# A change to a kernel

A Trainium2 kernel in raw Bass. Each change is traced through the code before it is run; then its result is given, and at the end why.

## The inputs

From the reference program:

~~~python
D_MODEL = 1024
BATCH = 1
SEQ = 512
DEPTH = 1
DEC_BATCH = 8
DEC_SEQ = 1
PAST_LEN = 2048
PAGE_SIZE = 128
HEAD_DIM = 64
MIX_WIDTH = D_MODEL
SGU_GROUPS = (MIX_WIDTH // 2) // HEAD_DIM
ATT_HEADS = (MIX_WIDTH // 2) // HEAD_DIM
SGU_WIDTH = SGU_GROUPS * HEAD_DIM
ATT_WIDTH = ATT_HEADS * HEAD_DIM
PROJ_COLS = 2 * SGU_WIDTH + 3 * ATT_WIDTH
CHUNK = 128
BLOCK = 128
DILATED_PATTERNS = ((128, 1), (512, 4), (2048, 16))
MAX_WINDOW = 2048
ROPE_THETA = 10000.0
N_EXPERT_GROUPS = 4
EXPERTS_PER_GROUP = 8
N_EXPERTS = N_EXPERT_GROUPS * EXPERTS_PER_GROUP
EXPERT_TOP_K = 2
D_EXPERT = 128
EPS = 1e-6
kernel_name = "hybrid_sgu_dilated_attn_hmoe_step"
_drawn_inputs = setup_inputs
def setup_inputs(seed: int = 0) -> dict:
    key = jax.random.key(seed)
    ks = jax.random.split(key, 20)
    f32 = jnp.float32
    nrm = lambda k, shape, scale: jax.random.normal(k, shape, f32) * scale
    buf = min(MAX_WINDOW, PAST_LEN)
    return {
        "x_prompt": nrm(ks[0], (BATCH, SEQ, D_MODEL), 1.0),
        "x_sample": nrm(ks[1], (DEC_BATCH, DEC_SEQ, D_MODEL), 1.0),
        "cache_win_k": nrm(ks[2], (DEPTH, DEC_BATCH, buf, ATT_HEADS, HEAD_DIM), 1.0),
        "cache_win_v": nrm(ks[3], (DEPTH, DEC_BATCH, buf, ATT_HEADS, HEAD_DIM), 1.0),
        "ln1_g": 1.0 + nrm(ks[4], (DEPTH, D_MODEL), 0.02),
        "w_in": nrm(ks[5], (DEPTH, D_MODEL, PROJ_COLS), D_MODEL ** -0.5),
        "sgu_norm_g": 1.0 + nrm(ks[6], (DEPTH, SGU_GROUPS, HEAD_DIM), 0.02),
        "sgu_w": nrm(ks[7], (DEPTH, SGU_GROUPS, CHUNK, CHUNK), CHUNK ** -0.5),
        "sgu_b": 1.0 + nrm(ks[8], (DEPTH, SGU_GROUPS, CHUNK), 0.02),
        "w_out": nrm(ks[9], (DEPTH, MIX_WIDTH, D_MODEL), MIX_WIDTH ** -0.5),
        "ln2_g": 1.0 + nrm(ks[10], (DEPTH, D_MODEL), 0.02),
        "w_router_group": nrm(ks[11], (DEPTH, D_MODEL, N_EXPERT_GROUPS), D_MODEL ** -0.5),
        "b_router_group": nrm(ks[12], (DEPTH, N_EXPERT_GROUPS), 0.01),
        "w_router_expert": nrm(ks[13], (DEPTH, D_MODEL, N_EXPERTS), D_MODEL ** -0.5),
        "b_router_expert": nrm(ks[14], (DEPTH, N_EXPERTS), 0.01),
        "w_gate": nrm(ks[15], (DEPTH, N_EXPERTS, D_MODEL, D_EXPERT), D_MODEL ** -0.5),
        "w_up": nrm(ks[16], (DEPTH, N_EXPERTS, D_MODEL, D_EXPERT), D_MODEL ** -0.5),
        "w_down": nrm(ks[17], (DEPTH, N_EXPERTS, D_EXPERT, D_MODEL), D_EXPERT ** -0.5),
        "lnf_g": 1.0 + nrm(ks[18], (D_MODEL,), 0.02),
    }
def setup_inputs(seed=0):
    import zlib
    import numpy as np
    out = dict(_drawn_inputs(seed))
    spreads = {}
    factors = {'sgu_norm_g': 2.786, 'ln2_g': 2.704, 'b_router_expert': 5.683, 'lnf_g': 2.908}
    for name, (base, spread) in spreads.items():
        noise = np.random.default_rng([zlib.crc32(name.encode()), seed]).standard_normal(out[name].shape)
        drawn = base * np.exp(spread * noise) if base else spread * noise
        out[name] = __import__('jax').numpy.asarray(drawn.astype(out[name].dtype))
    for name, factor in factors.items():
        out[name] = (out[name] * factor).astype(out[name].dtype)
    return out
~~~

## The kernel

This version passes the check below. Parts that the changes do not touch are left out, as marked.

~~~python
from contextlib import ExitStack
import numpy as np
import concourse.bass as bass
from concourse import mybir
F32 = mybir.dt.float32
I32 = mybir.dt.int32
F16 = mybir.dt.float16
ALU = mybir.AluOpType
ACT = mybir.ActivationFunctionType
AX = mybir.AxisListType.X
P = 128
D = 1024
KD = D // P
SEQ = 512
NS = 8
NT = SEQ // P + 1
HEADS, HD = 8, 64
W = HEADS * HD
PAST = 2048
DILATIONS = (1, 4, 16)
NPAT = len(DILATIONS)
NG, EPG = 4, 8
NE = NG * EPG
# ... lines 24 to 30 left out
EPS = 1e-6
SCALE = HD ** -0.5
NEG = -1e30
H_UP, W_UP = 16.0, 64.0
# ... lines 35 to 45 left out
C_GCODE = C_M100 + EPG
# ... lines 47 to 52 left out
def rows_of(t):
    return P if t < NT - 1 else NS
def constants():
# ... lines 56 to 76 left out
    c[:, C_GCODE:C_GCODE + NT * NG] = np.tile(np.arange(NG) - 100, NT)
# ... lines 78 to 97 left out
UNIT = {u: n for n, u in enumerate(UNITS)}
# ... lines 99 to 104 left out
TURNS = [("h", 2 * t + c) for t in range(NT) for c in range(2)]
# ... lines 106 to 108 left out
TURN_BANK = [n % 2 for n in range(TURNS.index(("sgu", 0)))] + [1] * (NT - 1)
TURN_BANK += [n % 2 for n in range(len(TURNS) - len(TURN_BANK))]
TURN = {u: n for n, u in enumerate(TURNS)}
# ... lines 112 to 117 left out
TWOS = [(i, c) for i in range(4) for c in range(HEADS // 2)]
# ... lines 119 to 121 left out
for _b, _rest in enumerate(([("u", 0)], [("u", 1)], [("u", 2)], [("u", 3.0)], [("u", 3.5), ("mix", 0), ("mix", 1)],
                            [("mix", 2), ("mix", 3), ("u", 4.0)], [("u", 4.5)], [])):
    FILL += [("pv", _b, part) for part in range(NPAT)]
    for _kind, _t in _rest:
        FILL += [(_kind, int(_t), part) for part in range(1 if _kind == "mix" else KD)
# ... lines 127 to 129 left out
def finished_in(n):
    return [(kind, t) for kind, t, part in fill_of(n) if kind == "mix" or kind != "pv" and part == KD - 1]
# ... lines 132 to 139 left out
def build(nc, x_prompt, x_sample, cache_k, cache_v, ln1_g, w_in, sgu_g, sgu_wt, sgu_w, sgu_bt, sgu_b,
          w_out, ln2_g, w_router, b_router, w_gate, w_up, w_down, lnf_g, const,
          y_prompt, y_sample, k_prompt, v_prompt, k_sample, v_sample, sgu_v_sample):
    h2_dram = nc.dram_tensor("h2_rows", (ROWS, D), F32, kind="Internal").ap()
    q_dram = nc.dram_tensor("sample_q", (NS, W), F32, kind="Internal").ap()
    y2_dram = nc.dram_tensor("expert_rows", (2 * ROWS, D), F32, kind="Internal").ap()
    with ExitStack() as ctx:
        def sb(name, shape, dt=F32):
            return ctx.enter_context(nc.sbuf_tensor(name, shape, dt))
        def sem(name):
            return ctx.enter_context(nc.semaphore(name))
        x = sb("x", [P, NT, D])
        hflat = sb("tokens_split", [P, KD * (SEQ + NS)])
        wflat = sb("weights_split", [P, 2 * KD * W])
        mid = sb("middle", [P, 4096 + 3072 + KD * P + 512])
        gain = sb("gain", [P, D])
        big = sb("big", [P, 4 * 6144])
        ident = sb("ident", [P, P])
        ones = sb("ones", [P, P], F16)
        half_consts = sb("half_consts", [P, 2, P], F16)
        ltri = sb("ltri", [P, P])
        iota = sb("iota", [P, TOTAL])
# ... lines 162 to 167 stand in the diff
        stat = sb("stat", [P, 72])
        epsc = sb("epsc", [P, 1])
        flag = sb("flag", [P, 1], I32)
        def cut(base, at, *shape):
            n = int(np.prod(shape))
            v = base[:, at:at + n]
            if len(shape) == 2:
                return v.rearrange("p (a b) -> p a b", a=shape[0])
# ... lines 176 to 179 left out
        h2T, gv = cut(mid, 7168, KD, P), mid[:, 8192:8704]
        before_h, iota_h = half_consts[:, 0, :], half_consts[:, 1, :]
        m100 = small[:, 0:EPG]
        gcode = small[:, EPG:EPG + NT * NG].rearrange("p (t g) -> p t g", t=NT)
        o = EPG + NT * NG
# ... lines 185 to 205 left out
        hbuf = cut(big, 15872, 2, D)
# ... lines 207 to 214 left out
        hT = hflat[:, :].bitcast(F16).rearrange("p (a k n) -> p a k n", a=2, k=KD)
        wg = wflat[:, :].bitcast(F16).rearrange("p (s a k n) -> p s a k n", s=2, a=2, k=KD)
# ... lines 217 to 222 left out
        places = [ew[:, slot] for slot in range(4)] + [once, sixth]
        yrow = cut(wflat, 6144, 2, D)
        xg = cut(hflat, 0, 2, D)
        xT = cut(hflat, 2048, 2, KD, P)
        s_sb = cut(att, 0, 2, 512)
        p_sb = cut(att, 1024, 2, 512)
        pt_sb = cut(att, 2048, 2, 512)
        qb = cut(att, 3072, 2, 512)
# ... lines 231 to 236 stand in the diff
        at = [0]
        def route(*shape):
            n = int(np.prod(shape))
            v = cut(att, at[0], *shape)
            at[0] += n
            return v
        onehot_p = route(NT * P).bitcast(F16).rearrange("p (a b) -> p a b", a=2 * NT)
# ... lines 244 to 248 left out
        L = route(NT, NG + NE)
        gmax, gsum, gp = route(NT), route(NT), route(NT)
        ge = route(NT, NG)
        gpick = route(NT, NG)
        gidx = route(NT)
        lmul = route(NT, NE)
# ... lines 255 to 261 left out
        O = route(NT * NE).bitcast(F16).rearrange("p (a e) -> p a e", a=2 * NT)
        OX = route(2 * NT, NE)
# ... lines 264 to 271 left out
        banks = [ctx.enter_context(nc.psum_tensor(f"bank{i}", [P, 512], F32)) for i in range(8)]
        acc, tp, sbk, ptb, ovb = banks[0:2], banks[2:4], banks[4:6], banks[6], banks[7]
        fin = ptb[:, 512 - 4 * NS:512]
        x_in = [sem(f"x_in{t}") for t in range(NT)]
        gain_in = sem("gain_in")
        ident_in, rope_in, mask_in, consts_in, gv_in, wt_in, wt_mask = [
            sem(n) for n in ("ident_in", "rope_in", "mask_in", "consts_in", "gv_in", "wt_in", "wt_masked")]
        w_loaded = [[sem(f"w_piece{i}_in_{place}") for i in range(PIECES)] for place in "ab"]
        kq_in = [sem(f"keys_and_q_in{i}") for i in range(2)]
        q_stored = sem("q_stored")
        v_in = [sem(f"v_in{i}") for i in range(2)]
        squares, h_ready = sem("squares"), sem("h_ready")
        tp_ready, tp_free_a, tp_free_d = sem("tp_ready"), sem("tp_free_scalar"), sem("tp_free_vector")
        turn_high, w_high, w_split, fin_high = sem("turn_high"), sem("w_high"), sem("w_split"), sem("fin_high")
        va_sum, va_root = sem("va_sum"), sem("va_root")
        acc_ready, free_d, free_a = sem("acc_ready"), sem("acc_free_vector"), sem("acc_free_scalar")
        q_ready, k_ready = sem("q_ready"), sem("k_ready")
        s_ready, masked_s, exp_done, p_scaled, p_turned, pt_copied, pv_done, att_high, att_low = [
            sem(n) for n in ("s_ready", "masked_s", "exp_done", "p_scaled", "p_turned", "pt_copied", "pv_done",
                             "att_high", "att_low")]
        ones_set, eps_set, rooted = sem("ones_set"), sem("eps_set"), sem("rooted")
        prods, sums = sem("prods"), sem("sums")
        self_s, st_ready, sall_ready, sexp, sp_ready, stb_ready, ptm_zeroed, ptm_ready, sample_pv, heads_masked, fin_ready, fin_copied, v_high, v_split = [
            sem(n) for n in ("self_s", "st_ready", "sall_ready", "sexp", "sp_ready", "stb_ready", "ptm_zeroed", "ptm_ready",
# ... lines 296 to 301 stand in the diff
        picks, ranks, onehots, tabs, tab_ready, flag_ready, cnt_ready = [
            sem(n) for n in ("picks", "ranks", "onehots", "tabs", "tab_ready", "flag_ready", "cnt_ready")]
        zeroed = sem("zeroed")
        gu_in = [sem(f"gate_up_in{i}") for i in range(SLOTS)]
        down_in = [sem(f"down_in{i}") for i in range(SLOTS)]
        gidx_copied, sidx_copied = sem("gidx_copied"), sem("sidx_copied")
        x_landed = [sem(f"x_landed{i}") for i in range(2)]
        y_landed = [sem(f"y_landed{i}") for i in range(2)]
        turned, xt_a, xt_d, gu_done, silu_done, hid_done, hid_turned, hid_copied, down_done, y_a, y_d = [
            sem(n) for n in ("turned", "x_copied_scalar", "x_copied_vector", "gate_up_done", "silu_done", "hid_done",
                             "hid_turned", "hid_copied", "down_done", "y_copied_scalar", "y_copied_vector")]
        out_k, out_v, out_s, y_out = sem("out_k"), sem("out_v"), sem("out_s"), sem("y_out")
        rows_in = [sem(f"rows_in{t}") for t in range(NT)]
        mixed, sq3, y_ready = sem("mixed"), sem("sq3"), sem("y_ready")
# ... lines 316 to 319 left out
        gate_v = [w[0].rearrange("e (p k) f -> p e (k f)", k=KD) for w in (w_gate, w_up)]
# ... lines 321 to 327 left out
        def left(eng, unit):
            scalar, count = evacuated(UNIT[unit])
            eng.wait_ge(free_a if scalar else free_d, count)
        def wait_turned_out(eng, unit):
            split, count = turned_out(TURN[unit])
            eng.wait_ge(tp_free_d if split else tp_free_a, count)
# ... lines 334 to 339 left out
        def _(sp):
            sp.dma_start(x[:, 0, :], xp[0]).then_inc(x_in[0], 16)
            sp.dma_start(x[:, 1, :], xp[1]).then_inc(x_in[1], 16)
            def load_w(n):
                if n == 4:
                    sp.wait_ge(self_s, 1)
                    sp.wait_ge(tp_ready, TURN[("k", NT - 2)] + 1)
                    sp.wait_ge(out_k, 32)
                elif n >= 1:
                    sp.wait_ge(w_split, PIECES * n)
                if n < 5:
                    at = GROUP_AT[W_ORDER[n]]
                    src = w_in_v[:, :, at:at + W]
                else:
                    src = w_out_v[:, :, (n - 5) * W:(n - 4) * W]
                for i, dst in enumerate(pieces(n)):
                    sp.dma_start(dst, src[:, 2 * i:2 * i + 2, :]).then_inc(w_loaded[n // 4][i], 16)
            def load_k(b):
                if b >= 2:
                    sp.wait_ge(prods, b - 1)
                for p_, dil in enumerate(DILATIONS):
                    src = cache_k[0, b, PAST - P * dil:PAST:dil].rearrange("j h d -> j (h d)")
                    sp.dma_start(kring[:, b % 2, p_, :], src).then_inc(kq_in[b % 2], 16)
            def load_q(b):
                sp.dma_start(qb[:, b % 2, :], q_dram[b].partition_broadcast(P)).then_inc(kq_in[b % 2], 16)
            def load_v(b):
                if b >= 2:
                    sp.wait_ge(v_split, b - 1)
                for p_, dil in enumerate(DILATIONS):
                    src = cache_v[0, b, PAST - P * dil:PAST:dil].rearrange("j h d -> j (h d)")
                    sp.dma_start(vr[:, b % 2, p_, :], src).then_inc(v_in[b % 2], 16)
# ... lines 371 to 374 left out
            sp.dma_start(cos[:, :, :], const[:, C_ROPE:C_ROPE + NT * HD].rearrange("p (t n) -> p t n", t=NT)).then_inc(rope_in, 16)
            sp.dma_start(sin[:, :, :], const[:, C_ROPE + NT * HD:C_LTRI].rearrange("p (t n) -> p t n", t=NT)).then_inc(rope_in, 16)
            load_k(0)
            load_w(1)
            load_k(1)
            sp.dma_start(gvb, sgu_g.partition_broadcast(P)).then_inc(gv_in, 16)
            sp.dma_start(mask, const[:, C_MASK:C_MASK + 4 * P]).then_inc(mask_in, 16)
# ... lines 382 to 388 stand in the diff
            sp.dma_start(b0[:, :], sgu_b.partition_broadcast(NS)).then_inc(consts_in, 16)
            load_w(2)
            sp.wait_ge(q_ready, NT)
            sp.dma_start(q_dram, qs[0:NS]).then_inc(q_stored, 16)
            sp.wait_ge(q_stored, 16)
            load_q(0)
            load_q(1)
# ... lines 396 to 424 left out
            sp.wait_ge(tp_ready, TURN[("sgu", NT - 1)] + 1)
# ... lines 426 to 428 left out
            sp.wait_ge(h2w[0], 16)
            whole(1)
            sp.wait_ge(out_v, 32)
            sp.wait_ge(h2w[1], 16)
# ... lines 433 to 436 left out
            for t in range(NT):
                sp.wait_ge(h2w[t], 16)
            sp.wait_ge(r_done, NT)
# ... lines 440 to 462 left out
            rows = big[:, 0:2 * NT * D].rearrange("p (t k n) -> p t k n", t=NT, k=2)
            for t in LAST_ORDER:
                n = rows_of(t)
                for k in range(2):
                    at = k * ROWS + t * P
                    sp.dma_start(rows[0:n, t, k], y2_dram[at:at + n, :]).then_inc(rows_in[t], 16)
            for i, t in enumerate(LAST_ORDER):
                sp.wait_ge(y_ready, i + 1)
                sp.dma_start(yp[t] if t < NT - 1 else ys, x[0:rows_of(t), t, :]).then_inc(y_out, 16)
            sp.wait_ge(y_out, 16 * NT)
        @block.gpsimd
        def _(pool):
            nc.gpsimd.memset(epsc[:], EPS).then_inc(eps_set, 1)
# ... lines 476 to 478 left out
            for b in range(NS):
# ... lines 480 to 486 left out
                nc.gpsimd.tensor_tensor(
                    prod[:, :, :], kring[:, b % 2],
                    qb[:, b % 2, :].unsqueeze(1).to_broadcast([P, NPAT, W]), ALU.mult).then_inc(prods, 1)
# ... lines 490 to 499 left out
            for t in range(NT):
                pool.wait_ge(h2_ready, t + 1)
                pool.dma_start(h2_dram[t * P:t * P + rows_of(t), :], h2n[0:rows_of(t), t % 2, :]).then_inc(h2w[t], 16)
# ... lines 503 to 505 left out
            for t in range(NT):
                pool.wait_ge(h2w[t], 16)
# ... lines 508 to 551 left out
        def _(act):
            act.dma_start(gain[:, :], ln1_g.partition_broadcast(P)).then_inc(gain_in, 16)
            act.dma_start(ident[:, :], const[:, C_IDENT:C_IDENT + P]).then_inc(ident_in, 16)
            def turn(unit, dst):
                n = TURN[unit]
                m = dst.shape[-1]
                act.wait_ge(tp_ready, n + 1)
                src = tp[TURN_BANK[n]][:, 0:4 * m].rearrange("p (c m) -> p c m", c=4)
                nc.scalar.activation(dst, src, ACT.Copy).then_inc(tp_free_a, 1)
            def turn_split(unit, dst):
                n = TURN[unit]
                m = dst.shape[-1]
                act.wait_ge(tp_ready, n + 1)
                src = tp[TURN_BANK[n]][:, 0:4 * m].rearrange("p (c m) -> p c m", c=4)
                nc.scalar.activation(dst, src, ACT.Copy, scale=H_UP).then_inc(turn_high, 1)
            def split_high(n, i):
# ... lines 568 to 570 left out
                nc.scalar.activation(wg[:, n % 2, 0, 2 * i:2 * i + 2, :], pieces(n)[i], ACT.Copy,
                                     scale=W_UP).then_inc(w_high, 1)
            def cols(t):
                return slice(t * P, t * P + rows_of(t))
            def root(sem_, count, v):
                act.wait_ge(sem_, count)
                nc.scalar.activation(v, v, ACT.Sqrt, bias=epsc[0:v.shape[0], :]).then_inc(rooted, 1)
            act.wait_ge(eps_set, 1)
            def square(t):
                act.wait_ge(x_in[t], 16)
                if t >= 2:
                    act.wait_ge(tp_ready, 2 * (t - 1))
                n = rows_of(t)
                nc.scalar.activation(hbuf[0:n, t % 2, :], x[0:n, t, :], ACT.Square, scale=D ** -0.5,
                                     accum_out=stat[0:n, t:t + 1]).then_inc(squares, 1)
# ... lines 586 to 606 left out
            def copy_unit(unit, dst):
                n = UNIT[unit]
                act.wait_ge(acc_ready, n + 1)
                nc.scalar.activation(dst, acc[n % 2][0:dst.shape[0], 0:W], ACT.Copy, scale=UNDO).then_inc(free_a, 1)
# ... lines 611 to 613 left out
            def va(t):
                n, rows = UNIT[("va", t)], rows_of(t)
# ... lines 616 to 620 left out
                nc.scalar.activation(sqt[0:rows], z, ACT.Square, scale=UNDO * HD ** -0.5).then_inc(free_a, 1)
                act.wait_ge(va_sum, t + 1)
                r8 = stat[0:rows, 48:56]
                nc.scalar.activation(r8, r8, ACT.Sqrt, bias=epsc[0:rows, :]).then_inc(va_root, 1)
# ... lines 625 to 628 left out
            def exps(n):
# ... lines 630 to 633 left out
                nc.scalar.activation(p_sb[:, n % 2, 0:width], s_sb[:, n % 2, 0:width], ACT.Exp, scale=-1.0,
                                     bias=negm[:, n:n + 1], accum_out=den[:, n:n + 1]).then_inc(exp_done, 1)
            def copy_pt(n):
                width = P * (TASKS[n][0] + 1)
                act.wait_ge(p_turned, n + 1)
                if n >= 2:
                    act.wait_ge(pv_done, n // 2)
                nc.scalar.activation(pt_sb[:, n % 2, 0:width], ptb[:, 0:width], ACT.Copy).then_inc(pt_copied, 1)
            def high_v(b):
# ... lines 643 to 645 left out
                if b >= 1:
                    act.wait_ge(sample_pv, b)
                nc.scalar.activation(vsplit[:, 0], vr[:, b % 2], ACT.Copy, scale=V_UP).then_inc(v_high, 1)
            def high_att(t):
                act.wait_ge(pv_done, 4 * (t + 1))
                nc.scalar.activation(attT[:, 0, :, cols(t)], ovb[:, :].rearrange("p (c m) -> p c m", c=4), ACT.Copy,
                                     scale=H_UP).then_inc(att_high, 1)
# ... lines 653 to 657 left out
            for n in range(len(TASKS)):
# ... lines 659 to 663 left out
                for kind, t in finished_in(n):
                    if kind != "mix":
                        copy_unit((kind, t), (vv if kind == "v" else uu)[0:rows_of(t), t, :])
# ... lines 667 to 672 left out
                if n == 5:
                    act.wait_ge(sall_ready, 1)
                    nc.scalar.activation(sall, sall, ACT.Exp, bias=stat[0:64, 11:12],
                                         accum_out=stat[0:64, 12:13]).then_inc(sexp, 1)
            high_att(NT - 2)
            act.wait_ge(fin_ready, 1)
            nc.scalar.activation(hT[:, 0, 4:8, cols(NT - 1)], fin.rearrange("p (c b) -> p c b", c=4),
                                 ACT.Copy, scale=H_UP * UNDO_PV).then_inc(fin_high, 1)
            turn_head("sgu", NT - 1)
            for i in range(PIECES):
# ... lines 683 to 708 stand in the diff
            nc.scalar.activation(ex, ex, ACT.Exp).then_inc(eexp, 1)
            act.wait_ge(h2_ready, NT)
            act.dma_start(gain[:, :], lnf_g.partition_broadcast(P)).then_inc(gain_in, 16)
            def copy_x(n, b):
                act.wait_ge(turned, n + 1)
                nc.scalar.activation(xT[:, b, 0:4, :], sbk[0][:, :].rearrange("p (k c) -> p k c", k=4),
                                     ACT.Copy).then_inc(xt_a, 1)
            def silu(n, b):
                act.wait_ge(gu_done, n + 1)
                nc.scalar.activation(sg[:, b], (ptb, ovb)[b][:, 0:FE], ACT.Silu).then_inc(silu_done, 1)
            def copy_hidden(n, b):
                act.wait_ge(hid_turned, n + 1)
                nc.scalar.activation(hidT[:, b], (ptb, ovb)[b][:, 2 * FE:2 * FE + P], ACT.Copy).then_inc(hid_copied, 1)
            def copy_y(n, b, first=False):
# ... lines 723 to 725 left out
                nc.scalar.activation(yrow[:, b, 0:512], (acc, tp)[b][0][:, :], ACT.Copy).then_inc(y_a, 1)
# ... lines 727 to 742 left out
            for i, t in enumerate(LAST_ORDER):
                n = rows_of(t)
                act.wait_ge(mixed, i + 1)
                nc.scalar.activation(hflat[0:n, 0:D], x[0:n, t, :], ACT.Square, scale=D ** -0.5,
                                     accum_out=stat[0:n, 24 + t:25 + t]).then_inc(sq3, 1)
                root(sq3, i + 1, stat[0:n, 24 + t:25 + t])
        @block.vector
        def _(dve):
            steps = {dv: 0, dv_more: 0}
            def step(ins, chain=dv):
                steps[chain] += 1
                ins.then_inc(chain, 1)
                dve.wait_ge(chain, steps[chain])
            V = nc.vector
            def low(unit, dst):
# ... lines 758 to 760 left out
                src = tp[TURN_BANK[n]][:, 0:4 * m].rearrange("p (c m) -> p c m", c=4)
# ... lines 762 to 773 left out
            dve.wait_ge(gain_in, 16)
            def norm(t):
                n = rows_of(t)
                dve.wait_ge(rooted, t + 1)
                step(V.reciprocal(stat[0:n, 5 + t:6 + t], stat[0:n, t:t + 1]))
                V.scalar_tensor_tensor(out=hbuf[0:n, t % 2, :], in0=x[0:n, t, :], scalar=stat[0:n, 5 + t:6 + t],
                                       in1=gain[0:n, :], op0=ALU.mult, op1=ALU.mult).then_inc(h_ready, 1)
            def rope(kind, t):
# ... lines 782 to 787 left out
                half = HD // 2
# ... lines 789 to 791 left out
                if kind == "q" and 2 <= t < NT - 1:
                    dve.wait_ge(tp_ready, TURN[("q", t - 2)] + 1)
                V.tensor_tensor(d3, z, tb(cos, 0, HD), ALU.mult)
                V.tensor_tensor(t3[:, :, 0:half], z[:, :, half:HD], tb(sin, 0, half), ALU.mult)
                V.tensor_tensor(t3[:, :, half:HD], z[:, :, 0:half], tb(sin, half, HD), ALU.mult).then_inc(free_d, 1)
                dve.wait_ge(free_d, evacuated(u)[1])
                V.tensor_tensor(dst, dst, rtmp[0:n], ALU.add).then_inc(q_ready if kind == "q" else k_ready, 1)
                dve.wait_ge(q_ready if kind == "q" else k_ready, t + 1)
            def sum_prod(b):
                dve.wait_ge(prods, b + 1)
                V.tensor_reduce(sT[:, :, b * HEADS:(b + 1) * HEADS],
                                prod[:, :, :].rearrange("p a (h n) -> p a h n", h=HEADS), AX, ALU.add).then_inc(sums, 1)
# ... lines 804 to 832 left out
            V.tensor_reduce(stat[0:NS, 32:40], pr.rearrange("p (h n) -> p h n", h=HEADS), AX, ALU.add).then_inc(self_s, 1)
            def add_mask(n):
# ... lines 835 to 839 left out
                V.tensor_tensor_reduce(out=s_sb[:, n % 2, 0:width], in0=sbk[n % 2][:, 0:width],
                                       in1=mask[:, (3 - i) * P:4 * P], scale=-SCALE, scalar=3.0e38,
                                       op0=ALU.add, op1=ALU.min, accum_out=negm[:, n:n + 1]).then_inc(masked_s, 1)
# ... lines 843 to 848 left out
            def low_att(t):
                dve.wait_ge(att_high, t + 1)
                V.scalar_tensor_tensor(out=attT[:, 1, :, cols(t)], in0=ovb[:, :].rearrange("p (c m) -> p c m", c=4),
                                       scalar=H_UP, in1=attT[:, 0, :, cols(t)],
                                       op0=ALU.mult, op1=ALU.subtract).then_inc(att_low, 1)
            def va(t):
# ... lines 855 to 859 left out
                V.tensor_reduce(r8, sqt[0:n].rearrange("p (h n) -> p h n", h=HEADS), AX, ALU.add).then_inc(va_sum, 1)
# ... lines 861 to 879 left out
            R = NS * HEADS
            def sample_scores():
# ... lines 882 to 888 left out
                V.tensor_scalar(stat[0:R, 11:12], stat[0:R, 13:14], -1.0, None, ALU.mult).then_inc(sall_ready, 1)
# ... lines 890 to 895 left out
            def sample_columns():
                dve.wait_ge(stb_ready, 1)
                dve.wait_ge(ptm_zeroed, 1)
                src = tp[1][:, 0:NPAT * R].rearrange("p (a r) -> p a r", a=NPAT)
# ... lines 900 to 903 left out
                for b, cols_ in diagonal:
                    V.scalar_tensor_tensor(out=ptm[:, :, b, 1, cols_], in0=src[:, :, cols_], scalar=P_UP,
                                           in1=ptm[:, :, b, 0, cols_], op0=ALU.mult, op1=ALU.subtract)
                V.tensor_scalar(own, tp[1][0:NS, NPAT * R:(NPAT + 1) * R], P_UP * V_UP, None, ALU.mult).then_inc(ptm_ready, 1)
            def mix(j):
                u = UNIT[("mix", j)]
                dve.wait_ge(acc_ready, u + 1)
                for g in range(2):
                    cols_ = slice((2 * j + g) * HD, (2 * j + g + 1) * HD)
                    src = acc[u % 2][:, g * 256:(g + 1) * 256].rearrange("p (t n) -> p t n", t=4)
                    last = V.scalar_tensor_tensor(out=uu[:, 0:4, cols_], in0=src,
                                                  scalar=bcol[:, 2 * j + g:2 * j + g + 1], in1=uu[:, 0:4, cols_],
                                                  op0=ALU.add, op1=ALU.mult)
# ... lines 917 to 922 left out
            for n in range(len(TASKS)):
# ... lines 924 to 927 left out
                for kind, t in finished_in(n):
                    if kind == "mix":
                        if t == 0:
                            left(dve, ("u", NT - 2))
# ... lines 932 to 938 left out
                    V.scalar_tensor_tensor(out=vsplit[:, 1], in0=vr[:, b % 2], scalar=V_UP, in1=vsplit[:, 0],
                                           op0=ALU.mult, op1=ALU.subtract).then_inc(v_split, 1)
                if n in TURN_AFTER:
                    low_head(*TURN_AFTER[n])
                if n in (1, 3):
                    sum_prod(NS - 2 + n // 2)
                if n == 5:
# ... lines 946 to 951 stand in the diff
                if n == 9:
                    sample_columns()
                if n == 10:
                    step(V.tensor_tensor(h8(tmp8), h8(vs_), g8(w00[:, :]), ALU.mult))
                    step(V.tensor_tensor(h8(tmp8), h8(tmp8), g8(b0[:, :]), ALU.add))
            left(dve, ("u", NT - 1))
            V.tensor_tensor(us, us, tmp8, ALU.mult).then_inc(sgu_s_ready, 1)
            dve.wait_ge(sample_pv, NS)
# ... lines 960 to 962 left out
            V.scalar_tensor_tensor(out=hT[:, 1, 4:8, cols(NT - 1)], in0=fin.rearrange("p (c b) -> p c b", c=4),
                                   scalar=H_UP * UNDO_PV, in1=hT[:, 0, 4:8, cols(NT - 1)],
                                   op0=ALU.mult, op1=ALU.subtract).then_inc(fin_copied, 1)
            low_head("sgu", NT - 1)
            for i in range(PIECES):
                split_low(6, i)
            def add_out(t, half):
                n, u = rows_of(t), UNIT[("out", 2 * t + half)]
                dve.wait_ge(acc_ready, u + 1)
# ... lines 972 to 1004 stand in the diff
            step(V.tensor_tensor(gpick, L4, over_t(gmax, NG), ALU.is_ge))
            step(V.tensor_tensor(gpick, gpick, gcode, ALU.mult))
            step(V.tensor_reduce(gidx, gpick, AX, ALU.min))
            step(V.tensor_tensor(gpick, over_r(m100[:, 0:NG]), over_t(gidx, NG), ALU.is_equal))
            og = gpick.unsqueeze(3).to_broadcast([P, NT, NG, EPG])
            le4 = L[:, :, NG:NG + NE].rearrange("p t (g e) -> p t g e", g=NG)
            lm4 = lmul.rearrange("p t (g e) -> p t g e", g=NG)
            step(V.tensor_tensor(lm4, le4, og, ALU.mult))
            step(V.tensor_reduce(sel, lmul.rearrange("p t (g e) -> p t e g", g=NG), AX, ALU.add))
            for k, s_ in enumerate((sel, sel2)):
# ... lines 1015 to 1017 left out
                step(V.tensor_tensor(pickt, pickt, over_r(m100), ALU.mult))
                step(V.tensor_reduce(i12[:, k, :], pickt, AX, ALU.min))
                step(V.tensor_tensor(ok, over_r(m100), over_t(i12[:, k, :], EPG), ALU.is_equal))
                if k == 0:
                    step(V.scalar_tensor_tensor(out=sel2, in0=ok, scalar=NEG, in1=sel, op0=ALU.mult, op1=ALU.add))
            V.tensor_tensor(ex, m12[:, 1, :], m12[:, 0, :], ALU.subtract).then_inc(eexp_in, 1)
            for k in range(2):
                rows_ = slice(k * NT, (k + 1) * NT)
                ins = V.tensor_tensor(
                    O[:, rows_].rearrange("p t (g e) -> p t g e", g=NG), og,
                    o12[:, rows_, :].unsqueeze(2).to_broadcast([P, NT, NG, EPG]), ALU.mult)
# ... lines 1029 to 1031 left out
            V.tensor_reduce(par, by_pair[:, :, :, 1], AX, ALU.add)
            step(V.tensor_tensor(pair_hot, by_pair[:, :, :, 0], by_pair[:, :, :, 1], ALU.add))
            V.tensor_tensor(val_q[0], pair_hot.unsqueeze(2).to_broadcast([P, 2 * NT, 2, PAIRS]),
                            val[:, :, :].unsqueeze(3).to_broadcast([P, 2 * NT, 2, PAIRS]), ALU.mult)
            dve.wait_ge(ranks, 1)
            pre = acc[0][:, 0:NT * NE].rearrange("p (t n) -> p t n", t=NT)
            for k in range(2):
                rows_ = slice(k * NT, (k + 1) * NT)
                ins = V.tensor_tensor(OX[:, rows_], pre, O[:, rows_], ALU.mult)
            step(ins)
            step(V.tensor_reduce(rk, OX, AX, ALU.add))
            V.tensor_scalar(r2, rk, float(CAP), 1000.0, ALU.is_ge, ALU.mult)
            step(V.scalar_tensor_tensor(out=r1, in0=par, scalar=float(CAP), in1=rk, op0=ALU.mult, op1=ALU.add))
# ... lines 1045 to 1050 left out
            def table(part, a, b, bank):
                m = b - a
                dve.wait_ge(tabs, part + 1)
                src = bank[:, 0:2 * m].rearrange("p (v n) -> p v n", v=2)
                dst = tab.rearrange("p (v n) -> p v n", v=2)[:, :, a:b]
                V.tensor_scalar(dst, src, FAR, None, ALU.add).then_inc(tab_ready, 1)
# ... lines 1057 to 1087 left out
            def copy_x(n, b):
                dve.wait_ge(turned, n + 1)
                V.tensor_copy(xT[:, b, 4:8, :], sbk[1][:, :].rearrange("p (k c) -> p k c", k=4)).then_inc(xt_d, 1)
            def hidden(n, b):
                dve.wait_ge(silu_done, n + 1)
                V.tensor_tensor(hid[:, b], (ptb, ovb)[b][:, FE:2 * FE], sg[:, b], ALU.mult).then_inc(hid_done, 1)
# ... lines 1094 to 1115 left out
            rows = big[:, 0:2 * NT * D].rearrange("p (t k n) -> p t k n", t=NT, k=2)
            dve.wait_ge(gain_in, 48)
            def add_rows(t):
# ... lines 1119 to 1123 left out
                V.scalar_tensor_tensor(out=xt, in0=rows[0:n, t, 1], scalar=gates[0:n, 1, t:t + 1], in1=xt,
                                       op0=ALU.mult, op1=ALU.add).then_inc(mixed, 1)
            def final_norm(i, t):
# ... lines 1127 to 1129 left out
                dve.wait_ge(rooted, 2 * NT + i + 1)
# ... lines 1131 to 1139 left out
        def _(pe):
            T = nc.tensor
            def turns(unit, parts):
                n = TURN[unit]
                bank = TURN_BANK[n]
                if bank in TURN_BANK[:n]:
                    before = n - 1 - TURN_BANK[:n][::-1].index(bank)
                    wait_turned_out(pe, TURNS[before])
                m = parts[0].shape[0]
                for c, src in enumerate(parts):
                    ins = T.transpose(tp[bank][:, c * m:(c + 1) * m], src, ident[0:m, 0:m])
                ins.then_inc(tp_ready, 1)
            def quarter(rows, base=0):
                return [rows[:, base + c * P:base + (c + 1) * P] for c in range(4)]
# ... lines 1154 to 1211 left out
            def pv(c):
                i, chunk = TWOS[c]
                pe.wait_ge(pt_copied, 2 * c + 2)
                if chunk == 0:
                    left(pe, ("v", i))
                    if i >= 1:
                        pe.wait_ge(att_low, i)
# ... lines 1219 to 1224 left out
                ins.then_inc(pv_done, 1)
            R = NS * HEADS
            def turn_scores():
                pe.wait_ge(sums, NS)
                pe.wait_ge(self_s, 1)
                pe.wait_ge(consts_in, 128)
                for p_ in range(NPAT):
                    T.transpose(tp[0][0:R, p_ * P:(p_ + 1) * P], sT[:, p_, :], ident[:, :])
                T.matmul(tp[0][0:R, 384:392], bindT, stat[0:NS, 32:40], start=True, stop=True).then_inc(st_ready, 1)
            def turn_probs():
# ... lines 1235 to 1237 left out
                T.matmul(tp[1][0:NS, NPAT * R:(NPAT + 1) * R], bind, diag, start=True, stop=True).then_inc(stb_ready, 1)
            def sample_values(b, p_):
# ... lines 1240 to 1251 left out
                if p_ == NPAT - 1:
                    ins.then_inc(sample_pv, 1)
            def mix(j):
# ... lines 1255 to 1259 left out
                for g in range(2):
                    ins = T.matmul(acc[u % 2][:, g * 256:(g + 1) * 256], wt[:, 2 * j + g, :],
# ... lines 1262 to 1274 left out
            def turn_head(kind, t):
                left(pe, ("mix", 3))
                turns((kind, t), quarter(uu[:, t]))
# ... lines 1278 to 1281 left out
            for n in range(len(TASKS)):
# ... lines 1283 to 1285 left out
                for piece in fill_of(n):
                    fill(*piece)
                if n % 2 == 1:
                    pv(n // 2)
                if n in TURN_AFTER:
                    turn_head(*TURN_AFTER[n])
                if n == 5:
# ... lines 1293 to 1309 stand in the diff
                free_wait(pe, u)
                pe.wait_ge(w_split, PIECES * (6 + half))
                wait_turned_out(pe, ("sgu", t))
                if t == NT - 1:
                    pe.wait_ge(fin_copied, 1)
                else:
                    pe.wait_ge(att_low, t + 1)
                for k in range(KD):
                    ins = three_passes(acc[u % 2][0:n, :], slice(t * P, t * P + n), k, (5 + half) % 2, slice(0, 512),
                                       attT if k >= 4 and t < NT - 1 else None)
                ins.then_inc(acc_ready, 1)
            project_out(0, 0)
            pe.wait_ge(heads_masked, 1)
            for c in range(4):
                ins = T.matmul(fin[:, c * NS:(c + 1) * NS], masked[:, c * P:(c + 1) * P], bind2, start=True, stop=True)
            ins.then_inc(fin_ready, 1)
            pe.wait_ge(sgu_s_ready, 1)
            turns(("sgu", NT - 1), quarter(uu[0:NS, 4]))
# ... lines 1328 to 1342 stand in the diff
            for k in range(2):
                T.matmul(acc[0][:, 0:NT * NE], before_h, picked[k], start=k == 0, stop=False)
            for t in range(NT - 1):
                later = NT - 1 - t
                for k in range(2):
                    ins = T.matmul(acc[0][:, (t + 1) * NE:NT * NE], ones[:, :],
                                   picked[k][:, t:t + 1, :].to_broadcast([P, later, NE]), start=False,
                                   stop=t == NT - 2 and k == 1)
            ins.then_inc(ranks, 1)
            def table_sums(part, a, b):
                m = b - a
                pe.wait_ge(onehots, part + 1)
                for kt in range(2 * NT):
                    n = rows_of(kt % NT)
                    ins = T.matmul(tp[part][:, 0:2 * m], onehot_p[0:n, kt, :], val_q[part][0:n, kt, :, :],
                                   start=kt == 0, stop=kt == 2 * NT - 1)
                ins.then_inc(tabs, 1)
            wait_turned_out(pe, ("h2", 2 * NT - 1))
            table_sums(0, 0, PAIRS)
            for a in range(2 * NT):
                ins = T.matmul(acc[1][:, 256:256 + NE], ones[:, :], O[:, a, :], start=a == 0, stop=a == 2 * NT - 1)
            ins.then_inc(cnt_ready, 1)
            def turn_x(n, b):
                pe.wait_ge(x_landed[b], gathered(n, b))
                for k in range(KD):
                    ins = T.transpose(sbk[k // 4][:, (k % 4) * P:(k % 4 + 1) * P], xg[:, b, k * P:(k + 1) * P], ident[:, :])
                ins.then_inc(turned, 1)
            def gate_up(base, j):
# ... lines 1371 to 1374 left out
                for k in range(KD):
                    for e in range(2):
                        ins = T.matmul((ptb, ovb)[b][e * CAP:(e + 1) * CAP, 0:2 * FE], xT[:, b, k, e * CAP:(e + 1) * CAP],
                                       places[slot][:, 0:2, e, k * FE:(k + 1) * FE], start=k == 0, stop=k == KD - 1)
                ins.then_inc(gu_done, 1)
            def turn_hidden(n, b):
                pe.wait_ge(hid_done, n + 1)
                T.transpose((ptb, ovb)[b][:, 2 * FE:2 * FE + P], hid[:, b], ident[:, :]).then_inc(hid_turned, 1)
# ... lines 1383 to 1456 left out
~~~

## The check

Each version is built for the chip and then run in the instruction-level simulator with its race detector on. The run must end, and the outputs must be finite and agree with the reference within bounds. A version can fail by a data race, a semaphore race, a deadlock, NaN or inf, wrong values, a read of memory that it has not written, or a refusal by the build. The simulator fills memory that was never written with NaN and refuses most reads of bytes that still belong to an earlier tile. The race detector takes semaphore waits and drains, with what follows from them, as order. Queue order serves between TensorE's matmuls and transposes, except in the row-tile case below; on another engine it does not order a compute instruction's write after an earlier compute instruction's read, whatever the distance. It also counts as data races, when nothing orders them, two engines on one PSUM bank and 32-partition quadrant, reads included; two matmuls from different row tiles of one tiling mode into one bank and quadrant; and two Pool instructions in which different Q7 cores both read or both write the same 16 partitions, the cores being counted from each operand's start partition. A wait on an engine's compute instruction covers its earlier compute instructions. Most reads of SBUF or PSUM bytes last written under another tensor's name are refused, padding included.

## Change 1, to the kernel above

~~~diff
--- before.py
+++ after.py
@@ -162,6 +162,7 @@
         small = sb("small", [P, C_END - C_M100])
         sT = sb("sT", [P, NPAT, NS * HEADS])
         wr = sb("wr", [P, KD, NG + NE])
+        gcol = sb("gcol", [P, KD])
         rbias = sb("rbias", [P, NG + NE])
         negm = sb("negm", [P, 32])
         den = sb("den", [P, 32])
@@ -231,6 +232,7 @@
         rtmp = cut(att, 0, W)
         vr = cut(vring, 0, 2, NPAT, W)
         h2n = cut(vring, 0, 2, D)
+        x_sampleT = sT.rearrange("p a b -> p (a b)")[:, 0:KD * NS].rearrange("p (k b) -> p k b", k=KD)
         wt = h2T
         gvb = gv[:, 0:W]
         sall = gv[0:NS * HEADS, 0:NPAT * P + 1]
@@ -296,6 +298,8 @@
                              "sample_pv", "heads_masked", "fin_ready", "fin_copied", "v_high", "v_split")]
         va_ready, sgu_s_ready = sem("va_ready"), sem("sgu_s_ready")
         sq2, h2_ready, r_done = sem("sq2"), sem("h2_ready"), sem("router_done")
+        gcol_in, wr_scaled, half_ms, times_gain = [sem(n) for n in ("gcol_in", "wr_scaled", "half_ms", "times_gain")]
+        rms_inverse = sem("rms_inverse")
         h2w = [sem(f"h2_written{t}") for t in range(NT)]
         dv, dv_more = sem("vector_step"), sem("vector_step_more_rounds")
         gexp_in, gexp, eexp_in, eexp = sem("gexp_in"), sem("gexp"), sem("eexp_in"), sem("eexp")
@@ -382,7 +386,9 @@
             sp.dma_start(ltri[:, :], const[:, C_LTRI:C_LTRI + P]).then_inc(consts_in, 16)
             sp.dma_start(iota[:, :], const[:, C_IOTA:C_IOTA + TOTAL]).then_inc(consts_in, 16)
             sp.dma_start(small[:, :], const[:, C_M100:C_END]).then_inc(consts_in, 16)
-            sp.dma_start(wr[:, :, :], w_router).then_inc(consts_in, 16)
+            by_chunk = w_router.rearrange("p k n -> (p k) n").rearrange("(c p) n -> p c n", p=P)
+            sp.dma_start(wr[:, :, :], by_chunk).then_inc(consts_in, 16)
+            sp.dma_start(gcol[:, :], ln2_g.rearrange("(c p) -> p c", p=P)).then_inc(gcol_in, 16)
             sp.dma_start(rbias[:, :], b_router.partition_broadcast(P)).then_inc(consts_in, 16)
             sp.dma_start(bcol[:, :], sgu_bt).then_inc(consts_in, 16)
             sp.dma_start(w00[:, :], sgu_w.partition_broadcast(NS)).then_inc(consts_in, 16)
@@ -683,26 +689,51 @@
                 split_high(6, i)
             act.wait_ge(h_ready, NT)
             act.dma_start(gain[:, :], ln2_g.partition_broadcast(P)).then_inc(gain_in, 16)
-            def square2(t):
-                n = rows_of(t)
-                left(act, ("out", 2 * t + 1))
-                act.wait_ge(sample_pv, NS)
-                if t >= 2:
-                    act.wait_ge(h2w[t - 2], 16)
-                    act.wait_ge(tp_ready, TURN[("h2", 2 * (t - 2) + 1)] + 1)
-                nc.scalar.activation(h2n[0:n, t % 2, :], x[0:n, t, :], ACT.Square, scale=D ** -0.5,
-                                     accum_out=stat[0:n, 16 + t:17 + t]).then_inc(sq2, 1)
-                root(sq2, t + 1, stat[0:n, 16 + t:17 + t])
-            def turn_h2(t):
+            def square2(t, half):
+                n, cols_ = rows_of(t), slice(half * 512, (half + 1) * 512)
+                left(act, ("out", 2 * t + half))
+                total = stat[0:n, 64 + t:65 + t] if half == 0 else stat[0:n, 16 + t:17 + t]
+                nc.scalar.activation(sbk[half][0:n, :], x[0:n, t, cols_], ACT.Square, scale=D ** -0.5,
+                                     accum_out=total).then_inc(sq2, 1)
+            def root2(t):
+                n, v = rows_of(t), stat[0:rows_of(t), 16 + t:17 + t]
+                act.wait_ge(sq2, 2 * t + 2)
+                act.wait_ge(half_ms, t + 1)
+                nc.scalar.activation(v, v, ACT.Sqrt, bias=stat[0:n, 64 + t:65 + t]).then_inc(rooted, 1)
+            def turn_x2(t, c):
+                if t == NT - 1:
+                    turn(("h2", 2 * t + c), x_sampleT[:, 4 * c:4 * c + 4, :])
+                    return
                 if t >= 1:
                     act.wait_ge(r_done, t)
                 else:
                     act.wait_ge(acc_ready, UNIT[("mix", 3)] + 1)
-                for c in range(2):
-                    turn(("h2", 2 * t + c), h2T[:, 4 * c:4 * c + 4, 0:rows_of(t)])
-            for t in range(NT):
-                square2(t)
-                turn_h2(t)
+                turn(("h2", 2 * t + c), h2T[:, 4 * c:4 * c + 4, :])
+            def scale_h2(t):
+                n = rows_of(t)
+                act.wait_ge(rms_inverse, t + 1)
+                act.wait_ge(times_gain, 2 * t + 2)
+                rows = h2n[0:n, t % 2, :]
+                nc.scalar.activation(rows, rows, ACT.Copy, scale=stat[0:n, 16 + t:17 + t]).then_inc(h2_ready, 1)
+            for t in range(3):
+                square2(t, 0)
+                square2(t, 1)
+                root2(t)
+                turn_x2(t, 0)
+                turn_x2(t, 1)
+                scale_h2(t)
+            square2(3, 0)
+            turn_x2(3, 0)
+            square2(3, 1)
+            root2(3)
+            turn_x2(3, 1)
+            scale_h2(3)
+            square2(NT - 1, 0)
+            turn_x2(NT - 1, 0)
+            square2(NT - 1, 1)
+            turn_x2(NT - 1, 1)
+            root2(NT - 1)
+            scale_h2(NT - 1)
             act.wait_ge(gexp_in, 1)
             nc.scalar.activation(ge, ge, ACT.Exp).then_inc(gexp, 1)
             act.wait_ge(eexp_in, 1)
@@ -946,6 +977,9 @@
                     dve.wait_ge(consts_in, 128)
                     V.tensor_copy(before_h, ltri[:, :])
                     V.tensor_copy(iota_h, iota[:, 0:P])
+                    dve.wait_ge(gcol_in, 16)
+                    V.tensor_tensor(wr[:, :, :], wr[:, :, :], gcol[:, :].unsqueeze(2).to_broadcast([P, KD, NG + NE]),
+                                    ALU.mult).then_inc(wr_scaled, 1)
                     sample_scores()
                 if n == 7:
                     sample_probs()
@@ -972,33 +1006,60 @@
                 xh = x[0:n, t, half * 512:(half + 1) * 512]
                 V.scalar_tensor_tensor(out=xh, in0=acc[u % 2][0:n, :], scalar=UNDO, in1=xh,
                                        op0=ALU.mult, op1=ALU.add).then_inc(free_d, 1)
+            def times(t, half):
+                n = rows_of(t)
+                if half == 0 and t >= 2:
+                    dve.wait_ge(h2w[t - 2], 16)
+                left(dve, ("out", 2 * t + half))
+                q = slice(64 * half, 64 * half + 64)
+                V.tensor_tensor(h2n[0:n, t % 2, :].rearrange("p (k q) -> p k q", k=KD)[:, :, q],
+                                x[0:n, t, :].rearrange("p (q k) -> p k q", k=KD)[:, :, q],
+                                gain[0:n, :].rearrange("p (q k) -> p k q", k=KD)[:, :, q], ALU.mult).then_inc(times_gain, 1)
+            def inverse(t):
+                v = stat[0:rows_of(t), 16 + t:17 + t]
+                dve.wait_ge(rooted, NT + t + 1)
+                V.reciprocal(v, v).then_inc(rms_inverse, 1)
+            def logits(t):
+                n = rows_of(t)
+                dve.wait_ge(r_done, t + 1)
+                dve.wait_ge(rms_inverse, t + 1)
+                return V.scalar_tensor_tensor(out=L[0:n, t, :], in0=ptb[0:n, t * 36:(t + 1) * 36],
+                                              scalar=stat[0:n, 16 + t:17 + t], in1=rbias[0:n, :],
+                                              op0=ALU.mult, op1=ALU.add)
+            def first_half(t):
+                v = stat[0:rows_of(t), 64 + t:65 + t]
+                dve.wait_ge(sq2, 2 * t + 1)
+                V.tensor_scalar(v, v, EPS, None, ALU.add).then_inc(half_ms, 1)
+            dve.wait_ge(pv_done, len(TWOS))
+            step(V.memset(L[:, NT - 1, :], 0.0))
             add_out(0, 0)
             add_out(1, 0)
-            for t in range(NT):
-                n = rows_of(t)
-                if t >= 2:
-                    add_out(t, 0)
+            dve.wait_ge(gain_in, 32)
+            times(0, 0)
+            times(1, 0)
+            add_out(0, 1)
+            times(0, 1)
+            add_out(1, 1)
+            times(1, 1)
+            first_half(0)
+            inverse(0)
+            for t in range(2, NT):
+                add_out(t, 0)
+                times(t, 0)
+                first_half(t - 1)
+                inverse(t - 1)
+                logits(t - 2)
+                if t == NT - 1:
+                    first_half(t)
                 add_out(t, 1)
-                left(dve, ("out", 2 * t + 1))
-                if t == 0:
-                    dve.wait_ge(gain_in, 32)
-                dve.wait_ge(rooted, NT + t + 1)
-                step(V.reciprocal(stat[0:n, 16 + t:17 + t], stat[0:n, 16 + t:17 + t]))
-                V.scalar_tensor_tensor(
-                    out=h2n[0:n, t % 2, :].rearrange("p (k q) -> p k q", k=KD),
-                    in0=x[0:n, t, :].rearrange("p (q k) -> p k q", k=KD), scalar=stat[0:n, 16 + t:17 + t],
-                    in1=gain[0:n, :].rearrange("p (q k) -> p k q", k=KD),
-                    op0=ALU.mult, op1=ALU.mult).then_inc(h2_ready, 1)
+                times(t, 1)
+            inverse(NT - 1)
+            logits(NT - 2)
+            step(logits(NT - 1))
             def over_t(v, m):
                 return v.unsqueeze(2).to_broadcast([P, v.shape[1], m])
             def over_r(v, t=NT):
                 return v.unsqueeze(1).to_broadcast([P, t, v.shape[1]])
-            dve.wait_ge(pv_done, len(TWOS))
-            step(V.memset(L[:, NT - 1, :], 0.0))
-            dve.wait_ge(r_done, NT)
-            lg = ptb[:, 0:NT * (NG + NE)].rearrange("p (t n) -> p t n", t=NT)
-            V.tensor_tensor(L[:, 0:NT - 1, :], lg[:, 0:NT - 1, :], over_r(rbias[:, :], NT - 1), ALU.add)
-            step(V.tensor_tensor(L[0:NS, NT - 1, :], lg[0:NS, NT - 1, :], rbias[0:NS, :], ALU.add))
             L4 = L[:, :, 0:NG]
             step(V.tensor_reduce(gmax, L4, AX, ALU.max))
             V.tensor_tensor(ge, L4, over_t(gmax, NG), ALU.subtract).then_inc(gexp_in, 1)
@@ -1293,17 +1354,18 @@
                     turn_scores()
                 if n == 8:
                     turn_probs()
-            def router(t):
+            def router(t, half):
                 n = rows_of(t)
-                wait_turned_out(pe, ("h2", 2 * t + 1))
-                for k in range(KD):
-                    ins = T.matmul(ptb[0:n, t * 36:(t + 1) * 36], h2T[:, k, 0:n], wr[:, k, :],
+                src = h2T if t < NT - 1 else x_sampleT
+                wait_turned_out(pe, ("h2", 2 * t + half))
+                for k in range(4 * half, 4 * half + 4):
+                    ins = T.matmul(ptb[0:n, t * 36:(t + 1) * 36], src[:, k, 0:n], wr[:, k, :],
                                    start=k == 0, stop=k == KD - 1)
-                ins.then_inc(r_done, 1)
-            def h2_turns(t):
-                pe.wait_ge(h2_ready, t + 1)
-                for c in range(2):
-                    turns(("h2", 2 * t + c), quarter(h2n[0:rows_of(t), t % 2, :], c * 512))
+                if half == 1:
+                    ins.then_inc(r_done, 1)
+            def x_turns(t, half):
+                left(pe, ("out", 2 * t + half))
+                turns(("h2", 2 * t + half), quarter(x[0:rows_of(t), t, :], half * 512))
             def project_out(t, half):
                 n = rows_of(t)
                 u = UNIT[("out", 2 * t + half)]
@@ -1328,15 +1390,33 @@
             project_out(1, 0)
             project_out(0, 1)
             project_out(1, 1)
-            h2_turns(0)
-            for t in range(2, NT):
-                project_out(t, 0)
-                router(t - 2)
-                project_out(t, 1)
-                h2_turns(t - 1)
-            router(NT - 2)
-            h2_turns(NT - 1)
-            router(NT - 1)
+            pe.wait_ge(wr_scaled, 1)
+            x_turns(0, 0)
+            x_turns(0, 1)
+            project_out(2, 0)
+            router(0, 0)
+            router(0, 1)
+            x_turns(1, 0)
+            x_turns(1, 1)
+            project_out(2, 1)
+            router(1, 0)
+            router(1, 1)
+            project_out(3, 0)
+            x_turns(2, 0)
+            x_turns(2, 1)
+            project_out(3, 1)
+            router(2, 0)
+            router(2, 1)
+            x_turns(3, 0)
+            project_out(4, 0)
+            x_turns(3, 1)
+            project_out(4, 1)
+            router(3, 0)
+            router(3, 1)
+            x_turns(4, 0)
+            router(4, 0)
+            x_turns(4, 1)
+            router(4, 1)
             pe.wait_ge(picks, 1)
             left(pe, ("out", 2 * NT - 1))
             picked = [O[:, k * NT:(k + 1) * NT, :] for k in range(2)]
~~~

### Trace

1. The diff, hunk by hunk.
 - `gcol` [P, 8] is a new SBUF tensor.
 - `x_sampleT` views the first 64 columns of `sT` as [P, 8, 8].
 - Five semaphores are new: `gcol_in`, `wr_scaled`, `half_ms`, `times_gain`, `rms_inverse`.
 - SP loads `wr` by contiguous chunk of features, and loads `gcol`.
 - ACT: `square2` is split by half into `sbk[half]`, with sums in stat columns 64+t and 16+t. `root2`, `turn_x2` and `scale_h2` are new.
 - DVE at n == 5 multiplies `wr` by `gcol`.
 - DVE: `times`, `inverse`, `logits` and `first_half` are new. Logits are read from `ptb` per tile, those of tiles 0 to 2 inside the loop, and the memset of `L` moves earlier.
 - PE: `router(t, half)` writes `ptb`, `x_turns` transposes raw `x`, and the sequence is rewritten.

2. Is the new feature order consistent? `x_turns` puts feature c*128+p on partition p of chunk c. `by_chunk` flattens (p k), then splits it as (c p), which is the same feature. `gcol` uses "(c p) -> p c". `h2n` keeps its old permutation: `times` half 0 takes q 0..63, which is features 0..511 and exactly the half that `add_out(t, 0)` wrote. The algebra x·g·w, later scaled by the inverse root, is right.

3. Constants: the eight loads on `consts_in` remain, so the wait for 128 stands. `gcol_in` has one increment of 16, waited for by DVE. PE waits `wr_scaled` 1 before the first router. `stat` has 72 columns and 64..68 fit; other users of those columns in left-out lines cannot be judged.

4. `x_sampleT` over `sT`: the last printed readers are the transposes in `turn_scores`. ACT writes it in `turn_x2(4, c)` after a `tp_ready` count raised by a later PE transpose, and a wait on that covers the earlier PE work. The destination is [P, 4, 8] and `m` = 8, matching the 32 columns the transposes wrote.

5. Removed waits: the old `square2` waited `sample_pv` and `h2w` because it wrote `h2n`, which lies over `vr`. It now writes `sbk`, and `h2n` is written by DVE `times`. DVE has already executed `dve.wait_ge(sample_pv, NS)`, and `times(t, 0)` waits `h2w[t - 2]`. That replaces both.

6. Does the chain run to the end?
 - t = 0: `first_half(0)` needs sq2 1. `root2(0)` needs sq2 2 and half_ms 1. `inverse(0)` needs rooted 6. `scale_h2(0)` needs rms_inverse 1 and times_gain 2, both issued before the loop.
 - t = 2: `times(2, 0)` needs h2w[0], which follows `scale_h2(0)`. `logits(0)` needs r_done 1, from `router(0, 1)`, which needs only `turn_x2(0, 1)`.
 - t = 4: `first_half(3)` needs sq2 7. `inverse(3)` needs `root2(3)`, whose square needs `add_out(3, 1)`, done on the trip before. `first_half(4)` needs sq2 9, after `add_out(4, 0)`, with `x_turns(3, 1)` issued after `project_out(4, 0)`.
 No cycle appears in the printed lines.

7. Are the split accumulation groups in `ptb` safe from each other? Each tile's second half follows its first before another tile's `start=True` in the same bank. Between `router(4, 0)` and `router(4, 1)` stand only transposes into `tp`. Groups complete one at a time, so clearing the bits leaves finished data intact.

8. The read of `ptb` is new in time. Before, DVE waited `r_done` NT, so all router matmuls were over. Now `logits(t)` has `dve.wait_ge(r_done, t + 1)` and reads `ptb[0:n, t * 36:(t + 1) * 36]`. `ptb` is one bank, and tile t+1 goes into columns of that same bank on the same partitions. Does anything keep `router(t + 1, 0)` away from `logits(t)`?

9. Take `logits(0)`, in trip t = 2. DVE order: `add_out(2, 0)`, `times(2, 0)`, `first_half(1)`, `inverse(1)`, `logits(0)`, `add_out(2, 1)`. PE order after `router(0, 1)`: `x_turns(1, 0)`, `x_turns(1, 1)`, `project_out(2, 1)`, `router(1, 0)`.
 PE's links back to DVE: `x_turns(1, half)` needs `add_out(1, half)`, before the loop. `project_out(2, 1)` reuses an accumulator through `free_wait`, whose body is not printed. Its accumulator is `acc[u % 2]`, and a previous user of that bank is an earlier unit. The latest possible, `add_out(2, 0)`, still precedes `logits(0)`.
 `router(1, 0)` also waits for `turn_x2(1, 0)` on ACT. ACT reaches that after `root2(1)`, which waits half_ms 2 from `first_half(1)`, again before `logits(0)`. `turn_x2(1, 0)` itself waits r_done 1 and `tp_ready`, both from PE.

10. In the other direction, `logits(0)` waits r_done 1 and rms_inverse 2 at most through its own queue. `inverse(1)` follows `root2(1)`, and nothing there waits for `router(1, 0)`, since r_done 2 comes later. So neither side waits for the other: after `root2(1)` ACT copies out two turns while DVE runs a reciprocal and then the `ptb` read, and PE starts `router(1, 0)`.
 The columns 0..35 and 36..71 are disjoint, but that does not help. The Trainium skill's PSUM page says a collision goes by bank and 32-partition quadrant, not by address, reads included. The check counts the same.

11. Later trips: `logits(1)` against `router(2, 0)` has the same form. PE's `project_out(3, 1)` needs at most `add_out(3, 0)`, which precedes `logits(1)`. `logits(2)` follows `inverse(3)`, and `router(3, 0)` stands behind `project_out(4, 1)`, again tied at most to `add_out(4, 0)`. `logits(3)` against `router(4, *)` has no return signal either. No semaphore is incremented by a loop `logits` at all; only a later DVE instruction's increment would cover it.

12. Remaining places. `square2` writes `sbk`, whose last printed users are the attention scores, ordered by `masked_s` before the exps. The early memset of `L` waits `pv_done`; other users of that region in left-out lines cannot be judged. `rbias` and `gain` have their waits. The operands are legal: one PSUM input per DVE instruction, and fp32 writes by ACT into PSUM.

13. Weighing: values, counts and liveness hold on the printed lines. The unordered pair of the DVE read of `ptb` in `logits(0)` and the PE write of `ptb` in `router(1, 0)` exists on every schedule. The forecast is a data race of the PSUM bank kind, met at the second tile's router.

Verdict before the run: it fails with a data race (chance of passing: 6 in 100).

### Result

The version was refused by the build.

~~~text
ValueError: Your last dimension for in_ln2_g ap.ap=[[1, 128], [128, 8]] isn't contiguous! This results in O(n) DMAs for 1 element each. Fix or silence with `dma_start(..., allow_slow_non_contiguous=True)` or `with nc.allow_non_contiguous_dma(reason=...)`, which add [1, 1] padding
  line 1534, in kernel: build(nc, *args)
  line 343, in build: @block.sync
  line 391, in _: sp.dma_start(gcol[:, :], ln2_g.rearrange("(c p) -> p c", p=P)).then_inc(gcol_in, 16)
~~~

## Trying a fix

The message refuses the SP load of `gcol`. The source `ln2_g.rearrange("(c p) -> p c", p=P)` becomes [[1, 128], [128, 8]]: its last dimension has 8 elements at step 128, so every element is a separate run. The change chose that order so that each half of the features fills four chunks. A repair without a flag needs contiguous runs and must keep the halves: let chunk k on partition p hold feature 512*(k//4) + 4*p + k%4. `gcol`, `wr` and the transposes of `x` must agree; `h2n` keeps its own order. Flags would only silence the check. Behind this, steps 8 to 11 found the `ptb` collision, which a count from `logits(t)` before `router(t + 1, 0)` would cure. There `logits(NT - 2)` must precede `inverse(NT - 1)`, since `root2(4)` follows `turn_x2(4, 1)`, hence `x_turns(4, 1)`, which PE issues after `router(4, 0)`.

~~~diff
--- before.py
+++ after.py
@@ -300,5 +300,5 @@
         sq2, h2_ready, r_done = sem("sq2"), sem("h2_ready"), sem("router_done")
         gcol_in, wr_scaled, half_ms, times_gain = [sem(n) for n in ("gcol_in", "wr_scaled", "half_ms", "times_gain")]
-        rms_inverse = sem("rms_inverse")
+        rms_inverse, logits_read = sem("rms_inverse"), sem("logits_read")
         h2w = [sem(f"h2_written{t}") for t in range(NT)]
         dv, dv_more = sem("vector_step"), sem("vector_step_more_rounds")
@@ -387,7 +387,8 @@
             sp.dma_start(iota[:, :], const[:, C_IOTA:C_IOTA + TOTAL]).then_inc(consts_in, 16)
             sp.dma_start(small[:, :], const[:, C_M100:C_END]).then_inc(consts_in, 16)
-            by_chunk = w_router.rearrange("p k n -> (p k) n").rearrange("(c p) n -> p c n", p=P)
-            sp.dma_start(wr[:, :, :], by_chunk).then_inc(consts_in, 16)
-            sp.dma_start(gcol[:, :], ln2_g.rearrange("(c p) -> p c", p=P)).then_inc(gcol_in, 16)
+            by_half = w_router.rearrange("p k n -> (p k) n").rearrange("(h p c) n -> p h (c n)", h=2, p=P)
+            sp.dma_start(wr[:, :, :].rearrange("p (h c) n -> p h (c n)", h=2), by_half).then_inc(consts_in, 16)
+            sp.dma_start(gcol[:, :].rearrange("p (h c) -> p h c", h=2),
+                         ln2_g.rearrange("(h p c) -> p h c", h=2, p=P)).then_inc(gcol_in, 16)
             sp.dma_start(rbias[:, :], b_router.partition_broadcast(P)).then_inc(consts_in, 16)
             sp.dma_start(bcol[:, :], sgu_bt).then_inc(consts_in, 16)
@@ -1049,11 +1050,11 @@
                 first_half(t - 1)
                 inverse(t - 1)
-                logits(t - 2)
+                logits(t - 2).then_inc(logits_read, 1)
                 if t == NT - 1:
                     first_half(t)
                 add_out(t, 1)
                 times(t, 1)
+            logits(NT - 2).then_inc(logits_read, 1)
             inverse(NT - 1)
-            logits(NT - 2)
             step(logits(NT - 1))
             def over_t(v, m):
@@ -1358,4 +1359,6 @@
                 n = rows_of(t)
                 src = h2T if t < NT - 1 else x_sampleT
+                if half == 0 and t >= 1:
+                    pe.wait_ge(logits_read, t)
                 wait_turned_out(pe, ("h2", 2 * t + half))
                 for k in range(4 * half, 4 * half + 4):
@@ -1366,5 +1369,6 @@
             def x_turns(t, half):
                 left(pe, ("out", 2 * t + half))
-                turns(("h2", 2 * t + half), quarter(x[0:rows_of(t), t, :], half * 512))
+                rows = x[0:rows_of(t), t, half * 512:(half + 1) * 512].rearrange("r (p c) -> r c p", c=4)
+                turns(("h2", 2 * t + half), [rows[:, c, :] for c in range(4)])
             def project_out(t, half):
                 n = rows_of(t)
~~~

The `gcol` source now ends in runs of 4 elements and `wr` in runs of 144, and all three users share one feature order, so the refusal should go and the sums hold. `consts_in` still gets eight loads. `logits_read` orders each `ptb` read before the next router, and `logits(3)` needs only `r_done` 4 and `rms_inverse` 4, so no cycle should form. The risks are left-out users of the `L` region or of stat columns 64 to 68. Chance of passing: 66 in 100.

The patched version passed the check.

The run confirms that the new feature order builds and gives right values; the patched version was not run on a chip. It cures the refusal: the runs of `gcol` are contiguous, with no flag. `logits_read` gives up the overlap of `logits(t)` with `router(t + 1, 0)`. No run tested the load alone, so the `ptb` race rests on the printed lines, as does the need for the swap before `inverse(NT - 1)`.

## Why change 1 failed

The deciding rule comes from the message: in a raw Bass kernel like this one, a `dma_start` whose last dimension is not contiguous raises `ValueError` unless silenced. The Trainium skill's page on DMA bandwidth and descriptors gives the reason: such a pattern lowers to one descriptor per element. It presents this as a cost. Before the change, `ln2_g` was loaded only through `partition_broadcast(P)`, with its elements in order along each row.

On a chip. The build refuses this version, so no program exists and nothing reaches a chip.

The trace in hindsight. Step 2 quoted `gcol` uses "(c p) -> p c" and tested only which feature lands where. Step 12 then wrote "The operands are legal" after looking at compute operands. Neither wrote out the step and count of each dimension of the DMA's source.

Step 11 is also partly wrong: in the failing version `logits(3)` cannot meet `router(4, 0)`. It stands behind `inverse(4)`, which needs `root2(4)`, issued after `turn_x2(4, 1)`, whose `tp_ready` comes from PE work behind `router(4, 0)`. Only `router(4, 1)` stays loose.

Step 13 forecast a data race as the failure, and the result was a refusal by the build. The race of steps 8 to 10 was never met in a run, because the build stopped first and the patched version orders the pair. By the printed lines it is likely real: before the change DVE waited `r_done` NT, after all router matmuls, and that wait was what kept the read of the bank apart from them.

To carry over. When a change to a raw Bass kernel adds a DMA through a transposing rearrange, write out the step and count of each dimension: in raw Bass this builder refuses a last dimension that is not contiguous unless the call, or `nc.allow_non_contiguous_dma` around it, allows it.
